# A change to a kernel

A Trainium2 kernel in Tile. Each change is traced through the code before it is run; then its result is given, and at the end why.

## The inputs

From the reference program:

~~~python
D_MODEL = 2048
BATCH = 1
SEQ = 256
DEPTH = 1
GRID_W = 64
CTX_LEN = 256
DA_HEADS = 8
DA_DH = 64
DA_DV = 2 * DA_DH
GLA_HEADS = 4
GLA_DK = 128
GLA_DV = 256
GLA_RANK = 16
GLA_TAU = 16.0
GLA_CHUNK = 64
PEER_HEADS = 8
PEER_NKEYS = 128
PEER_NEXP = PEER_NKEYS * PEER_NKEYS
PEER_DQ = 256
PEER_TOPK = 16
PEER_TOK_BLOCK = 128
Q_BLOCK = 128
ROPE_BASE = 10000.0
EPS = 1e-6
DA_QK_W = DA_HEADS * 2 * DA_DH
DA_V_W = DA_HEADS * DA_DV
GLA_QK_W = GLA_HEADS * GLA_DK
GLA_V_W = GLA_HEADS * GLA_DV
IN_WIDTHS = (DA_QK_W, DA_QK_W, DA_V_W, GLA_QK_W, GLA_QK_W, GLA_V_W, GLA_V_W, 2 * GLA_RANK, D_MODEL, D_MODEL)
IN_W = sum(IN_WIDTHS)
kernel_name = 'hybrid_diffattn_gla_peer_dit_block'
_drawn_inputs = setup_inputs
def setup_inputs(seed: int = 0) -> dict:
    key = jax.random.key(seed)
    ks = list(jax.random.split(key, 32))
    nrm = lambda shape, s: jax.random.normal(ks.pop(), shape, jnp.float32) * s
    D = D_MODEL
    return {
        'x': nrm((BATCH, SEQ, D), 1.0),
        'c': nrm((BATCH, D), 1.0),
        'ctx': nrm((BATCH, CTX_LEN, D), 1.0),
        'c_ctx': nrm((D,), 1.0),
        'ada_w': nrm((DEPTH, D, 6 * D), 0.5 * D ** -0.5),
        'ada_b': nrm((DEPTH, 6 * D), 0.01),
        'norm1_g': 1.0 + nrm((DEPTH, D), 0.02),
        'norm2_g': 1.0 + nrm((DEPTH, D), 0.02),
        'w_in': nrm((DEPTH, D, IN_W), D ** -0.5),
        'da_qn_g': 1.0 + nrm((DEPTH, DA_DH), 0.02),
        'da_kn_g': 1.0 + nrm((DEPTH, DA_DH), 0.02),
        'da_lam_q1': nrm((DEPTH, DA_DH), 0.1),
        'da_lam_k1': nrm((DEPTH, DA_DH), 0.1),
        'da_lam_q2': nrm((DEPTH, DA_DH), 0.1),
        'da_lam_k2': nrm((DEPTH, DA_DH), 0.1),
        'da_subln_g': 1.0 + nrm((DEPTH, DA_DV), 0.02),
        'gla_w2_f': nrm((DEPTH, GLA_RANK, GLA_QK_W), GLA_RANK ** -0.5),
        'gla_b_f': nrm((DEPTH, GLA_QK_W), 0.1),
        'gla_w2_b': nrm((DEPTH, GLA_RANK, GLA_QK_W), GLA_RANK ** -0.5),
        'gla_b_b': nrm((DEPTH, GLA_QK_W), 0.1),
        'gla_norm_g': 1.0 + nrm((DEPTH, GLA_DV), 0.02),
        'w_br_a': nrm((DEPTH, DA_V_W, D), DA_V_W ** -0.5),
        'w_br_b': nrm((DEPTH, GLA_V_W, D), GLA_V_W ** -0.5),
        'w_out': nrm((DEPTH, D, D), D ** -0.5),
        'peer_wq': nrm((DEPTH, D, PEER_HEADS * PEER_DQ), D ** -0.5),
        'peer_keys': nrm((DEPTH, PEER_HEADS, 2, PEER_NKEYS, PEER_DQ // 2), (PEER_DQ // 2) ** -0.5),
        'peer_u': nrm((DEPTH, PEER_NEXP, D), D ** -0.5),
        'peer_v': nrm((DEPTH, PEER_NEXP, D), 1.0),
    }
def setup_inputs(seed=0):
    import zlib
    import numpy as np
    out = dict(_drawn_inputs(seed))
    spreads = {}
    factors = {'norm1_g': 4.56,
     'da_qn_g': 8.0,
     'da_kn_g': 8.0,
     'da_lam_q1': 8.0,
     'da_lam_k1': 7.496,
     'da_lam_q2': 200.0,
     'da_lam_k2': 4.628,
     'da_subln_g': 180.339,
     'gla_b_f': 5.594,
     'gla_b_b': 5.371,
     'gla_norm_g': 18.993,
     'norm2_g': 21.846}
    for name, (base, spread) in spreads.items():
        noise = np.random.default_rng([zlib.crc32(name.encode()), seed]).standard_normal(out[name].shape)
        drawn = base * np.exp(spread * noise) if base else spread * noise
        out[name] = __import__('jax').numpy.asarray(drawn.astype(out[name].dtype))
    for name, factor in factors.items():
        out[name] = (out[name] * factor).astype(out[name].dtype)
    return out
~~~

## The kernel

This version passes the check below. Parts that the changes do not touch are left out, as marked.

~~~python
from contextlib import ExitStack
import concourse.bass as bass
import concourse.tile as tile
from concourse import mybir
from concourse._compat import with_exitstack
F32 = mybir.dt.float32
F32R = mybir.dt.float32r
U32 = mybir.dt.uint32
AF = mybir.ActivationFunctionType
OP = mybir.AluOpType
AX = mybir.AxisListType
PSUM = bass.MemoryType.PSUM
DRAM = bass.MemoryType.DRAM
D = 2048
T = 256
KT = 16
# ... lines 17 to 26 left out
class Stream:
    def __init__(self, nc, pool, blocks, nraw, nsplit, look, on_pool=(), whole=()):
        self.nc, self.pool, self.blocks, self.on_pool, self.whole = nc, pool, blocks, on_pool, whole
# ... lines 30 to 33 left out
    def later(self, f):
        self.pend.append(f)
    def flush(self):
        while self.pend:
            self.pend.pop(0)()
    def load_to(self, n):
        while self.d < min(n, len(self.blocks)):
            r = self.pool.tile([128, 1024], F32, name="wraw", bufs=self.nraw)
            self.nc.sync.dma_start(r, self.blocks[self.d])
            self.raw[self.d] = r
            self.d += 1
    def next(self):
        nc = self.nc
        while self.s < min(self.i + self.look, len(self.blocks)):
            self.load_to(self.s + self.nraw)
            r = self.raw.pop(self.s)
            if self.s in self.whole:
                self.parts[self.s] = (r, None)
                self.s += 1
                continue
            hi = self.pool.tile([128, 1024], F32R, name="whi", bufs=self.nsplit)
            lo = self.pool.tile([128, 1024], F32R, name="wlo", bufs=self.nsplit)
            nc.scalar.activation(hi, r, AF.Copy)
            e = nc.gpsimd if self.s in self.on_pool else nc.vector
            e.tensor_tensor(lo, r, hi.bitcast(F32), OP.subtract)
            self.parts[self.s] = (hi, lo)
            self.s += 1
        self.load_to(self.s + self.nraw)
        p = self.parts.pop(self.i)
        self.i += 1
        self.flush()
        return p
class Jobs:
    def __init__(self):
        self.lanes = {}
    def add(self, lane, gen, wait=1):
        self.lanes.setdefault(lane, []).append([wait, gen])
    def tick(self, n=1):
        for lane in list(self.lanes.values()):
            if lane:
                j = lane[0]
                j[0] -= n
                if j[0] <= 0:
                    try:
                        j[0] = next(j[1]) or 1
                    except StopIteration:
                        lane.pop(0)
# ... lines 81 to 87 left out
def block_kernel(ctx, tc, a, out, dbg=None):
    nc = tc.nc
    ctx.enter_context(tc.manual_schedule())
    V, S, G, PE = nc.vector, nc.scalar, nc.gpsimd, nc.tensor
    cst = ctx.enter_context(tc.tile_pool(name="cst", bufs=1))
    wpool = ctx.enter_context(tc.tile_pool(name="wpool", bufs=1))
    dram = ctx.enter_context(tc.tile_pool(name="dram", bufs=1, space=DRAM))
    wa, br = (lambda i: [a["w_a"][2 * i], a["w_a"][2 * i + 1]]), (lambda i: [a["w_br"][i]])
    blocks, on_pool = [], set()
    for i in range(49 + NGA):
        if i == 0 or (i < 25 and i % 3 != 0) or (25 <= i < 49 and (i - 25) % 6 < 3):
            on_pool |= {len(blocks) + 1} if i < 25 and i % 3 == 1 else {len(blocks), len(blocks) + 1}
        blocks += wa(i)
    for m in range(16):
        if m + NGA < 16:
            blocks += wa(49 + m + NGA)
        on_pool |= {len(blocks), len(blocks) + 2}
# ... lines 105 to 111 stand in the diff
    ccols = cst.tile([128, 2, KT], F32)
    nc.sync.dma_start(ccols, a["ccols"])
    K0 = cst.tile([128, C_END0], F32)
    ident = K0[:, C_ID:C_ID + 128]
    eps = cst.tile([128, 1], F32)
    V.memset(eps, EPS)
    one = cst.tile([128, 1], F32)
    V.memset(one, 1.0)
    def rsqrt(pool, v, shape, name, ytag=None, ttag=None):
        y = pool.tile(shape, F32, name=name + "y", tag=ytag or name + "y", bufs=1)
        t = pool.tile(shape, F32, name=name + "t", tag=ttag or name + "t", bufs=1)
        S.activation(t, v, AF.Ln, bias=eps[:, 0:1])
        S.activation(y, t, AF.Exp, scale=-0.5)
        V.scalar_tensor_tensor(t, v, EPS, y, op0=OP.add, op1=OP.mult)
        V.scalar_tensor_tensor(t, t, -0.5, y, op0=OP.mult, op1=OP.mult)
        V.scalar_tensor_tensor(y, t, 1.5, y, op0=OP.add, op1=OP.mult)
        return y
    def explog():
        S.preload_act_table_set("natural_log_exp_and_others")
    def split(hi, lo, x):
        S.activation(hi, x, AF.Copy)
        V.tensor_tensor(lo, x, hi.bitcast(F32), OP.subtract)
    nlam = cst.tile([128, 1], F32)
# ... lines 135 to 140 stand in the diff
    pst = ExitStack()
    ps = pst.enter_context(tc.tile_pool(name="ps1", bufs=1, space=PSUM))
    def sp(name):
        return ps.tile([128, 512], F32, name="sp", bufs=5)
# ... lines 145 to 150 stand in the diff
        nc.sync.dma_start(K0, a["consts0"])
        gs1 = p0.tile([128, KT, 2], F32)
        ada1 = p0.tile([128, 32, 2], F32)
        o2048 = p0.tile([128, 128], F32)
        G.memset(o2048, 1.0 / 2048)
        xs = p0.tile([128, KT, 512], F32)
        sc = p0.tile([128, 2, KT], F32)
        cm = p0.tile([128, KT, 128], F32R)
        G.memset(cm.bitcast(F32), 0.0)
# ... lines 160 to 165 stand in the diff
        V.tensor_tensor(cm[:, :, 2:4].rearrange("p k c -> p c k"), sc,
                        cm[:, :, 0:2].bitcast(F32).rearrange("p k c -> p c k"), OP.subtract)
        ss = sp("ss")
        acols = sp("acols")[:, 0:64].rearrange("p (a b) -> p a b", b=2)
        rows, normed = {}, [0]
        tot = p0.tile([128, 512], F32)
        def cols_job(g):
            r = rows.pop(g)
            for j in range(4):
                PE.matmul(acols[:, 4 * g + j, :], r[0:4, j * 128:(j + 1) * 128],
                          K0[0:4, C_SEL:C_SEL + 2], start=True, stop=True)
            yield 1
            c = slice(4 * g, 4 * g + 4)
            V.tensor_tensor(ada1[:, c], acols[:, c],
                            P[:, P_ADAB:P_ADAB + 32][:, c, None].to_broadcast([128, 4, 2]), OP.add)
            if g >= 4:
                k0 = 4 * g - 16
                V.scalar_tensor_tensor(gs1[:, k0:k0 + 4], ada1[:, c], 1.0,
                                       P[:, P_N1 + k0:P_N1 + k0 + 4][:, :, None].to_broadcast([128, 4, 2]),
                                       op0=OP.add, op1=OP.mult)
                jobs.add("h", h_job(k0), 1)
        def h_job(k0):
            while normed[0] < k0 + 4:
                yield 1
            for n in range(6):
                if n < 4:
                    k = k0 + n
# ... lines 193 to 195 left out
                if 1 <= n < 5:
                    S.activation(H[:, 0, k0 + n - 1], xs[:, k0 + n - 1], AF.Copy)
                if n >= 2:
                    k = k0 + n - 2
                    V.tensor_tensor(H[:, 1, k], xs[:, k], H[:, 0, k].bitcast(F32), OP.subtract)
                yield 1
        def norm_job():
            for k in range(0, KT, 4):
                nc.sync.dma_start(xs[:, k:k + 4, 0:256], a["ctx_t"][:, k:k + 4])
                nc.sync.dma_start(xs[:, k:k + 4, 256:512], a["x_t"][:, k:k + 4])
                yield 1
            yield 2
            for k in range(KT):
                if k == 0:
                    S.activation(tot, xs[:, 0], AF.Square)
                else:
                    sq = p0.tile([128, 512], F32, name="sq", bufs=2)
                    S.activation(sq, xs[:, k], AF.Square)
                    G.tensor_tensor(tot, tot, sq, OP.add)
                yield 1
            PE.matmul(ss, o2048, tot, start=True, stop=True)
            yield 1
            rstd = rsqrt(p0, ss, [128, 512], "n1")
            yield 2
            for k in range(0, KT, 2):
                G.tensor_tensor(xs[:, k:k + 2], xs[:, k:k + 2],
                                rstd[:, None, :].to_broadcast([128, 2, 512]), OP.mult)
                normed[0] = k + 2
                yield 1
        def lam_job():
            lamv = p0.tile([128, 4, 64], F32, name="lamv", tag="sq", bufs=2)
            nc.sync.dma_start(lamv, a["lam"][None].to_broadcast([128, 4, 64]))
            yield 4
            lsum = p0.tile([128, 2], F32)
            for i in range(2):
                V.scalar_tensor_tensor(lamv[:, 2 * i], lamv[:, 2 * i], 1.0, lamv[:, 2 * i + 1],
                                       op0=OP.mult, op1=OP.mult, accum_out=lsum[:, i:i + 1])
            S.activation(lsum, lsum, AF.Exp)
            V.tensor_tensor(nlam, lsum[:, 1:2], lsum[:, 0:1], OP.subtract)
# ... lines 235 to 238 left out
        for g in (0, 4, 1, 5, 2, 6, 3, 7):
            acc = ps.tile([128, 512], F32, name="acc", bufs=3)
            for q in range(8):
                hi, lo = A.next()
                for j in range(2):
                    k = q * 2 + j
                    c = slice(j * 512, (j + 1) * 512)
                    if lo is None:
                        PE.matmul(acc[0:4], cf[:, k], hi[:, c], start=False, stop=(k == KT - 1))
                    else:
                        PE.matmul(acc, cm[:, k], hi[:, c], start=(k == 0), stop=False)
                        PE.matmul(acc, cm[:, k], lo[:, c], start=False, stop=(k == KT - 1))
                jobs.tick()
            rows[g] = p0.tile([4, 512], F32, name="rows", bufs=1)
            S.activation(rows[g], acc[0:4], AF.Copy)
            jobs.add("cols", cols_job(g), 1)
        W.load_to(3)
        jobs.drain()
    if dbg:
        dbg("H", H.bitcast(F32).rearrange("p a k t -> p (a k t)"))
        if dbg.upto == 0:
            pst.close()
            mid.close()
            return
    yst = ExitStack()
    ypool = yst.enter_context(tc.tile_pool(name="ypool", bufs=1))
    o256 = ypool.tile([128, 128], F32)
    V.memset(o256, 1.0 / 256)
    YA = ypool.tile([128, 2, 8, 256], F32R)
    glr = ypool.tile([32, 512], F32)
    in2 = ExitStack()
    handoff = yst.enter_context(tc.tile_pool(name="handoff", bufs=1))
    ade = []
# ... lines 272 to 281 stand in the diff
                ade.append((cb, i, q, r))
                if len(ade) > 2:
                    ada2_sum(*ade.pop(0))
                yield wait[i % len(wait)]
            while ade:
                ada2_sum(*ade.pop(0))
                yield 1
        c = slice(i0, i1)
        V.tensor_tensor(gcols[:, c], gpart[:, c, 0], gpart[:, c, 1], OP.add)
        V.tensor_tensor(gcols[:, c], gcols[:, c], P[:, P_ADAB + 32:P_ADAB + 96][:, c], OP.add)
    def ada2_sum(cb, i, q, r):
        V.scalar_tensor_tensor(r, r, 1.0, cb, op0=OP.mult, op1=OP.mult, accum_out=gpart[:, i, q:q + 1])
    def product(c0, n, out_, rhs=None, nk=KT):
        acc = ps.tile([128, 512], F32, name="acc", bufs=3)
        for k in range(nk):
            if k % 8 == 0:
                hi, lo = W.next()
            h = hi[:, (k % 8) * 128:(k % 8) * 128 + 128]
            l = lo[:, (k % 8) * 128:(k % 8) * 128 + 128]
            src = H if rhs is None else rhs
            mh, ml = src[:, 0, k, c0:c0 + n], src[:, 1, k, c0:c0 + n]
            PE.matmul(acc[:, :n], h, mh, start=(k == 0), stop=False)
            PE.matmul(acc[:, :n], h, ml, start=False, stop=False)
            PE.matmul(acc[:, :n], l, mh, start=False, stop=(k == nk - 1))
            if (k + 1) % (1024 // n) == 0:
                jobs.tick()
        W.later(lambda: out_(acc))
    def da_values(pool, vt, vh, vl):
        p = sp("vt")
        for b in range(4):
            PE.transpose(p[:, b * 128:(b + 1) * 128], vt[:, b * 128:(b + 1) * 128], ident)
        yield 1
        S.activation(vh, p, AF.Copy)
        yield 1
        V.tensor_tensor(vl, p, vh.bitcast(F32), OP.subtract)
        yield
    def newton(t, v, y):
        V.scalar_tensor_tensor(t, v, EPS, y, op0=OP.add, op1=OP.mult)
        V.scalar_tensor_tensor(t, t, -0.5, y, op0=OP.mult, op1=OP.mult)
        V.scalar_tensor_tensor(y, t, 1.5, y, op0=OP.add, op1=OP.mult)
    def da_head(pool, j, tq, sq, sk, vh, vl):
        psk = sp("ssk")
        PE.matmul(psk, K[:, C_B64:C_B64 + 128], sk, start=True, stop=True)
        psq = sp("ssq")[:, 0:4]
        for b in range(2):
            PE.matmul(psq[:, 2 * b:2 * b + 2], sq[:, b * 128:(b + 1) * 128], K[:, C_BLK2:C_BLK2 + 2],
# ... lines 328 to 333 left out
        for v, y, t in ((psk, rk, tk_), (psq, rq, tq_)):
            S.activation(t, v, AF.Ln, bias=eps[:, 0:1])
# ... lines 336 to 341 left out
        V.tensor_scalar(rq, rq, 0.125, None, op0=OP.mult)
# ... lines 343 to 345 left out
        V.tensor_tensor(sw, sw, K[:, C_SIN:C_SIN + 256][:, None, :].to_broadcast([128, 2, 256]), OP.mult)
        yield 1
        V.tensor_tensor(xq, xq, K[:, C_COS:C_COS + 256][:, None, :].to_broadcast([128, 2, 256]), OP.mult)
# ... lines 349 to 353 left out
        ah = pool.tile([128, 4, 256], F32R, name="ah", bufs=1)
        al = pool.tile([128, 4, 256], F32R, name="al", bufs=1)
        sc, pt = {}, {}
        def scores(b):
            for m in range(2):
                s = sc[b, m] = sp("s")
                PE.matmul(s, tq[m * 64:m * 64 + 64, 512 + b * 128:640 + b * 128],
                          tq[m * 64:m * 64 + 64, 0:512], start=True, stop=True)
        def maxima(b):
            for m in range(2):
                V.reduce_max(mx[:, 2 * b + m:2 * b + m + 1], sc[b, m], axis=AX.X)
            c = slice(2 * b, 2 * b + 2)
            V.scalar_tensor_tensor(mx[:, c], mx[:, c], -1.0, rq[:, c], op0=OP.mult, op1=OP.mult)
        def exps(b):
            pt[b] = pool.tile([128, 2, 512], F32, name="pt", bufs=2)
            for m in range(2):
                i = 2 * b + m
                S.activation(pt[b][:, m], sc[b, m], AF.Exp, bias=mx[:, i:i + 1], scale=rq[:, i:i + 1],
                             accum_out=z[:, i:i + 1])
# ... lines 373 to 378 left out
        def turn(b):
            p = sp("at")
            for k in range(4):
                PE.transpose(p[:, k * 128:(k + 1) * 128], pt[b][:, 0, k * 128:(k + 1) * 128], ident)
# ... lines 383 to 393 left out
        p0 = turn(0)
        yield 1
        exps(1)
        c0, c1 = slice(0, 128), slice(128, 256)
        S.activation(ah[:, :, c0], p0, AF.Copy)
        yield 1
        combine(1)
        V.tensor_tensor(al[:, :, c0], p0, ah[:, :, c0].bitcast(F32), OP.subtract)
# ... lines 402 to 404 left out
        S.activation(ah[:, :, c1], p1, AF.Copy)
        yield 1
        V.tensor_tensor(al[:, :, c1], p1, ah[:, :, c1].bitcast(F32), OP.subtract)
        jobs.add("db", da_out(pool, j, ah, al, vh, vl), 1)
        yield
    def da_out(pool, j, ah, al, vh, vl):
        o = sp("o")[:, 0:256]
        for k in range(4):
            c = slice(k * 128, (k + 1) * 128)
            PE.matmul(o, vh[:, c], ah[:, k], start=(k == 0), stop=False)
            PE.matmul(o, vh[:, c], al[:, k], start=False, stop=False)
            PE.matmul(o, vl[:, c], ah[:, k], start=False, stop=(k == 3))
        yield 1
        so = pool.tile([128, 256], F32, name="so", bufs=1)
        S.activation(so, o, AF.Square)
        og = pool.tile([128, 256], F32, name="og", bufs=1)
        S.activation(og, o, AF.Copy, scale=sub8[:, 0:1])
        yield 1
        pm = sp("om")[:, 0:256]
        PE.matmul(pm, o128, so, start=True, stop=True)
# ... lines 425 to 428 left out
        S.activation(t, pm, AF.Ln, bias=eps[:, 0:1])
        S.activation(y, t, AF.Exp, scale=-0.5)
        V.tensor_scalar(v, pm, EPS, FMAX, op0=OP.add, op1=OP.min)
# ... lines 432 to 434 left out
        V.scalar_tensor_tensor(y, t, 1.5, y, op0=OP.add, op1=OP.mult)
        V.tensor_tensor(og, og, y, OP.mult)
        yield 1
        S.activation(YA[:, 0, j], og, AF.Copy)
        yield 1
        V.tensor_tensor(YA[:, 1, j], og, YA[:, 0, j].bitcast(F32), OP.subtract)
        yield
    ev = handoff
    def da_units(pool, j):
        t = {}
        def v_out(acc):
            vt = ev.tile([128, 512], F32, name="vt", bufs=2)
            S.activation(vt, acc, AF.Copy)
# ... lines 448 to 451 left out
        def k_out(acc):
# ... lines 453 to 455 left out
            S.activation(t["sk"], acc, AF.Square)
            S.activation(t["tq"][:, 0:512], acc, AF.Copy, scale=P[:, P_KG:P_KG + 1])
        def q_out(acc):
            t["sq"] = pool.tile([128, 256], F32, name="sq", bufs=2)
            S.activation(t["sq"], acc[:, 0:256], AF.Square)
            S.activation(t["tq"][:, 512:768], acc[:, 0:256], AF.Copy, scale=P[:, P_QG:P_QG + 1])
            jobs.add("da", da_head(pool, j, t["tq"], t["sq"], t["sk"], t["vh"], t["vl"]), 1)
        product(0, 512, v_out)
        product(0, 512, k_out)
        product(256, 256, q_out)
    def gla_head(pool, h, kt, qt, vts, gr):
# ... lines 467 to 471 left out
        def values(u):
            pv[u] = sp("vn")
            for b in range(4):
                PE.transpose(pv[u][:, b * 128:(b + 1) * 128], vts[u][:, b * 128:(b + 1) * 128], ident)
        def values_copy(u):
            S.activation(vn[:, :, u * 128:(u + 1) * 128], pv[u].rearrange("p (b v) -> p b v", b=4), AF.Copy)
        def gate_in(d):
            z[d] = sp("z")
            PE.matmul(z[d], w2[:, d, h * 128:(h + 1) * 128], glr, start=True, stop=True)
        def gate_exp(d):
            e[d] = big("e", "X")
            S.activation(e[d], z[d], AF.Abs, bias=bcol[d])
# ... lines 484 to 487 left out
        def gate_ln(d):
            S.activation(e[d], e[d], AF.Ln, bias=one[:, 0:1])
        def gate_sum(d):
            V.tensor_tensor(la[d], la[d], e[d], OP.subtract)
            bt[d] = pool.tile([128, 512], F32, name="bt", bufs=2)
            r = slice(None, None, 1 if d == 0 else -1)
            V.tensor_tensor_scan(bt[d][:, r], KG[:, C_SMF:C_SMF + 512], la[d][:, r], 0.0, op0=OP.mult, op1=OP.add)
        qi, ki, ks, dec = {}, {}, {}, {}
        def decays(d):
# ... lines 497 to 501 left out
            ks[d] = big("k_st", "X")
# ... lines 503 to 505 left out
            V.tensor_tensor(ks[d].rearrange("p (c t) -> p c t", c=8), last.to_broadcast([128, 8, 64]), b3,
                            OP.subtract)
# ... lines 508 to 515 left out
        def inner(d):
            if d == 0:
                att[0] = sp("att").rearrange("p (d b i) -> p d b i", d=2, b=2)
            for b in range(2):
                c = slice(b * 128, (b + 1) * 128)
                PE.matmul(att[0][:, d, b], ki[d][:, c], qi[d][:, c], start=True, stop=True)
        def inner_mask():
            for d in range(2):
                m = KG[:, (C_MF, C_MB)[d]:(C_MF, C_MB)[d] + 128].bitcast(U32)
                V.copy_predicated(am[:, d], m[:, None, :].to_broadcast([128, 2, 128]), att[0][:, d])
            V.tensor_tensor(am[:, 0], am[:, 0], am[:, 1], OP.add)
        kn, pk = {}, {}
        def turn(d):
            pk[d] = sp("kn")
            for b in range(4):
                c = slice(b * 128, (b + 1) * 128)
                PE.transpose(pk[d][:, c], ks[d][:, c], ident)
        def turn_copy(d):
            kn[d] = big("kn", "Y")
            S.activation(kn[d], pk[d], AF.Copy)
        order = {0: list(range(8)), 1: [3, 2, 1, 0, 7, 6, 5, 4]}
        states, cur, pst_ = {0: {}, 1: {}}, {}, {}
        def state_mm(d, i0):
            p = pst_[d, i0] = [sp("st") for _ in range(2)]
# ... lines 540 to 551 left out
                new = pool.tile([128, 256], F32, name="S", bufs=10)
# ... lines 553 to 616 left out
        o = sp("go")
        first = True
        for u in range(2):
            for b in range(2):
                PE.matmul(o[:, u * 256 + b * 128:u * 256 + b * 128 + 128], vn[:, 2 + b, u * 128:(u + 1) * 128],
                          am[:, 0, b], start=first, stop=False, skip_group_check=True)
                first = False
            for d in range(2):
                for c in range(4):
                    PE.matmul(o[:, u * 256 + c * 64:u * 256 + c * 64 + 64],
                              states[d][4 + c][:, u * 128:(u + 1) * 128], qi[d][:, c * 64:c * 64 + 64],
                              start=False, stop=(d == 1 and c == 3), skip_group_check=True)
        yield 1
        so = big("gso", "X")
        S.activation(so, o, AF.Square)
# ... lines 632 to 636 left out
        pm = sp("gm")[:, 0:256]
# ... lines 638 to 642 left out
        S.activation(t, pm, AF.Ln, bias=eps[:, 0:1])
        S.activation(y, t, AF.Exp, scale=-0.5)
        yield 1
        newton(t, pm, y)
        V.tensor_tensor(og, og, y[:, None, :].to_broadcast([128, 2, 256]), OP.mult)
        yield 1
        yh, yl = (YB[:, i, 2 * h:2 * h + 2] for i in range(2))
        S.activation(yh, og, AF.Copy)
        yield 1
        V.tensor_tensor(yl, og, yh.bitcast(F32), OP.subtract)
        yield
    def gla_units(h, start):
        t = {"v": []}
        def k_out(acc):
            t["k"] = ev.tile([128, 512], F32, name="kt", bufs=2)
            S.activation(t["k"], acc, AF.Copy)
        def v_out(acc):
            vt = ev.tile([128, 512], F32, name="vt", bufs=2)
            S.activation(vt, acc, AF.Copy)
            t["v"].append(vt)
        def q_out(acc):
            t["q"] = ev.tile([128, 256], F32, name="qt", bufs=2)
            S.activation(t["q"], acc[:, 0:256], AF.Copy, scale=128.0 ** -0.5)
            t["r"] = ev.tile([128, 2, 256], F32, name="gr", bufs=2)
        def r_out(u, acc):
            S.activation(t["r"][:, u], acc[:, 0:256], AF.Copy)
            if u:
                S.activation(t["r"], t["r"], AF.Silu)
                explog()
                start(h, t["k"], t["q"], t["v"], t["r"])
        product(0, 512, k_out)
        product(0, 512, v_out)
        product(0, 512, v_out)
        product(256, 256, q_out)
        product(256, 256, lambda acc: r_out(0, acc))
        product(256, 256, lambda acc: r_out(1, acc))
    explog()
    with tc.tile_pool(name="dapool", bufs=1) as pool:
# ... lines 681 to 687 left out
        product(0, 512, lambda acc: S.activation(glr, acc[0:32], AF.Copy))
        for j in range(8):
            da_units(pool, j)
        held = []
        gla_units(0, lambda *t: held.append(t))
        W.flush()
# ... lines 694 to 716 left out
    def gate(m):
        def out_(acc):
            GA[m] = gapool.tile([128, 256], F32, name="ga", bufs=NGA + 2)
            S.activation(GA[m], acc[:, 0:256], AF.Copy)
        product(256, 256, out_)
# ... lines 722 to 724 left out
    if dbg:
        dbg("YA", YA.bitcast(F32).rearrange("p a k t -> p (a k t)"))
        dbg("YB", YB.bitcast(F32).rearrange("p a k t -> p (a k t)"))
        dbg("gcols", gcols[:, 0:NADA2])
        if dbg.upto == 1:
            in2.close()
            pst.close()
            yst.close()
            mid.close()
            return
    in2.close()
# ... lines 736 to 751 stand in the diff
                S.activation(ga, ga, AF.Sigmoid)
                t["z"] = pool.tile([128, 256], F32, name="zt", bufs=2)
                V.tensor_tensor(t["z"], acc[:, 0:256], ga, OP.mult)
            def g_out(acc, t=t):
                t["g"] = pool.tile([128, 256], F32, name="gb", bufs=2)
                S.activation(t["g"], acc[:, 0:256], AF.Sigmoid)
            def b_out(acc, m=m, t=t):
                V.tensor_tensor(t["g"], acc[:, 0:256], t["g"], OP.mult)
                V.tensor_tensor(t["z"], t["z"], t["g"], OP.add)
                split(H[:, 0, m, 0:256], H[:, 1, m, 0:256], t["z"])
            product(0, 256, a_out, YA, 8)
            product(256, 256, g_out)
# ... lines 764 to 839 stand in the diff
    A0 = act_a.tile([128, 128 - NB, T], F32)
    tst = ExitStack()
    tk = tst.enter_context(tc.tile_pool(name="tk", bufs=1))
    keys = tk.tile([128, 16, 128], F32)
    nc.scalar.dma_start(keys, a["keys_t"])
    top = tk.tile([128, 2, 128], F32)
    I1 = tk.tile([128, 2, 128], F32)
    I2 = tk.tile([128, 2, 128], F32)
    io16 = K0[:, C_IOTA:C_IOTA + 16]
    def best16(vals, idx, x):
        V.max(vals[:, 0:8], x)
        V.max_index(idx[:, 0:8], vals[:, 0:8], x)
        V.match_replace(out=x, in_to_replace=vals[:, 0:8], in_values=x, imm_value=-FMAX)
        V.max(vals[:, 8:16], x)
        V.max_index(idx[:, 8:16], vals[:, 8:16], x)
    def score(h, q):
        p = sp("sc")
# ... lines 857 to 862 left out
        S.activation(s.rearrange("p a k -> p (a k)"), p, AF.Copy)
        jobs.add("route", route(h, s), 1)
        yield
    def route(h, s):
        for b in range(2):
# ... lines 868 to 875 left out
            V.tensor_tensor(cand, v[:, 0][:, :, None].to_broadcast([128, 16, 16]),
                            v[:, 1][:, None, :].to_broadcast([128, 16, 16]), OP.add)
# ... lines 878 to 886 left out
            for i, dst in ((0, I1), (1, I2)):
                oh = tk.tile([128, 16, 16], F32, name="oh", bufs=2)
                V.tensor_tensor(oh, pf[:, i][:, :, None].to_broadcast([128, 16, 16]),
                                io16[:, None, :].to_broadcast([128, 16, 16]), OP.is_equal)
                V.tensor_tensor(oh, oh, il[:, i][:, None, :].to_broadcast([128, 16, 16]), OP.mult)
                V.reduce_sum(dst[:, b, 16 * h:16 * h + 16], oh, axis=AX.X)
                yield 1
    def weigh():
# ... lines 895 to 898 left out
        V.tensor_tensor(t4, t4, m[:, :, :, None].to_broadcast([128, 2, 8, 16]), OP.subtract)
# ... lines 900 to 903 left out
        V.reduce_sum(z, t4, axis=AX.X)
        V.reciprocal(z, z)
        V.tensor_tensor(t4, t4, z[:, :, :, None].to_broadcast([128, 2, 8, 16]), OP.mult)
        yield 3
        p = sp("tt")
        p2 = sp("tt")
        for b in range(2):
            PE.transpose(p[:, b * 128:(b + 1) * 128], I1[:, b], ident)
            PE.transpose(p[:, 256 + b * 128:256 + (b + 1) * 128], I2[:, b], ident)
            PE.transpose(p2[:, b * 128:(b + 1) * 128], top[:, b], ident)
        S.activation(I1T, p[:, 0:256], AF.Copy)
        S.activation(I2T, p[:, 256:512], AF.Copy)
        S.activation(GT, p2[:, 0:256], AF.Copy)
        yield
    for h in range(8):
        qs = []
        def q_out(acc, h=h, qs=qs):
            q = tk.tile([128, 256], F32, name="q", bufs=4)
            S.activation(q, acc[:, 0:256], AF.Copy)
            qs.append(q)
# ... lines 924 to 931 stand in the diff
    A1 = None
    pool = None
    park = dram.tile([(G1 - G0) // 2, 128, 512], F32)
    def act(i, n=1):
        t, j = (A0, i) if i < 128 - NB else (A1, i - 128 + NB)
        return t[:, j:j + n].rearrange("p a t -> p (a t)")
    def experts_in(i0, out_):
        acc = ps.tile([128, 512], F32, name="acc", bufs=3)
        for i in range(2):
            o = acc[:, i * 256:(i + 1) * 256]
            for k in range(KT):
                if k % 8 == 0:
                    hi, lo = W.next()
                c = slice((k % 8) * 128, (k % 8) * 128 + 128)
                PE.matmul(o, hi[:, c], H2[:, 0, k], start=(k == 0), stop=False)
                PE.matmul(o, hi[:, c], H2[:, 1, k], start=False, stop=False)
                PE.matmul(o, lo[:, c], H2[:, 0, k], start=False, stop=(k == KT - 1))
                if k % 4 == 3:
                    jobs.tick()
        W.later(lambda: out_(i0, acc))
# ... lines 952 to 969 left out
    def gains(pool, n):
        oh1, oh2, gp = {}, {}, {}
        def marks1(t0):
            oh1[t0] = pool.tile([128, n, 128], F32, name="oh1", bufs=3)
            V.tensor_tensor(oh1[t0], iota[:, None, :].to_broadcast([128, n, 128]),
                            I1T[:, t0:t0 + n][:, :, None].to_broadcast([128, n, 128]), OP.is_equal)
        def marks2(t0):
            oh2[t0] = pool.tile([128, n, 128], F32, name="oh2", bufs=2)
            for t in range(n):
                G.tensor_scalar(oh2[t0][:, t], iota, I2T[:, t0 + t:t0 + t + 1], None, op0=OP.is_equal)
                S.activation(oh1[t0][:, t], oh1[t0][:, t], AF.Copy, scale=GT[:, t0 + t:t0 + t + 1])
        def join(t0):
            o1, o2 = oh1.pop(t0), oh2.pop(t0)
            p = gp[t0] = sp("G")[:, 0:n * 128].rearrange("p (t i) -> p t i", t=n)
            for t in range(n):
                PE.matmul(p[:, t], o2[:, t], o1[:, t], start=True, stop=True)
        def apply(t0):
            p = gp.pop(t0)
# ... lines 988 to 992 left out
        for m in range(T // n + 3):
            for f, lag in ((marks1, 0), (apply, 3), (join, 2), (marks2, 1)):
                if 0 <= m - lag < T // n:
# ... lines 996 to 999 left out
    W.flush()
# ... lines 1001 to 1003 left out
    A1 = act_b.tile([128, NB, T], F32)
    with tc.tile_pool(name="gpool", bufs=1, side="right") as pool:
        jobs.add("gains", gains(pool, 2))
        for i in range(G0, G1, 2):
            experts_in(i, out_park)
        W.flush()
        jobs.drain()
    with tc.tile_pool(name="lpool", bufs=1, side="right") as pool:
        jobs.add("fetch", fetch())
        for i in range(G1, 128, 2):
            experts_in(i, out_last)
        W.flush()
    h2st.close()
# ... lines 1017 to 1027 stand in the diff
        lo = pool.tile([128, T], F32R, name="alo", bufs=3)
        split(hi, lo, act(i))
        parts[i] = (hi, lo)
    part(0)
    for i in range(128):
        if i + 1 < 128:
            part(i + 1)
# ... lines 1035 to 1055 stand in the diff
    c = np.ascontiguousarray
    def ktiles(w):
        n = w.shape[1] // 128
        return w.reshape(-1, 8, 128, n, 128).transpose(3, 0, 2, 1, 4).reshape(n, -1, 128, 1024)
    def cols(v):
        return v.reshape(-1, 128).T
    r = {}
    ada = A["ada_w"][0]
    r["ada1"] = c(ada[:, :4096].reshape(8, 2, 128, 2, 4, 512).transpose(4, 3, 0, 2, 1, 5).reshape(64, 128, 1024))
    r["ada2"] = c(ada[:, 4096:].T.reshape(64, 128, 2048))
    w = A["w_in"][0]
    at, offs = 0, {}
    for nme, n in (("dq", 1024), ("dk", 1024), ("dv", 1024), ("gq", 512), ("gk", 512), ("gv", 1024),
                   ("gr", 1024), ("glr", 32), ("ga", 2048), ("gb", 2048)):
        offs[nme] = at
        at += n
    starts = [offs["glr"]]
    for j in range(8):
        starts += [offs[n] + 128 * j for n in ("dv", "dk", "dq")]
    for h in range(4):
        starts += [offs["gk"] + 128 * h, offs["gv"] + 256 * h, offs["gv"] + 256 * h + 128,
                   offs["gq"] + 128 * h, offs["gr"] + 256 * h, offs["gr"] + 256 * h + 128]
    starts += [offs["ga"] + 128 * m for m in range(16)] + [offs["gb"] + 128 * m for m in range(16)]
# ... lines 1079 to 1094 stand in the diff
    r["params"] = c(np.concatenate([
        cols(A["norm1_g"][0]), cols(A["norm2_g"][0]), cols(A["ada_b"][0]), two(A["da_qn_g"][0]),
        two(A["da_kn_g"][0]), cols(A["da_subln_g"][0]), cols(A["gla_b_f"][0]), cols(A["gla_b_b"][0]),
        cols(A["gla_norm_g"][0])], 1))
    k0, k, kg = (np.zeros((128, n), np.float32) for n in (C_END0, C_END, C_END2))
    p = np.arange(128)
    k0[:, C_ID:C_ID + 128] = np.eye(128)
    k0[:, C_IOTA:C_IOTA + 128] = p[None]
    k0[:, C_SEL:C_SEL + 2] = p[:, None] % 2 == np.arange(2)[None]
    same = p[:, None] // 64 == p[None] // 64
    k[:, C_B64:C_B64 + 128] = same / 64
    kg[:, C_MF:C_MF + 128] = same & (p[None] >= p[:, None])
    kg[:, C_MB:C_MB + 128] = same & (p[None] <= p[:, None])
    k[:, C_BLK2:C_BLK2 + 2] = (p[:, None] // 64 == np.arange(2)[None]) / 64
    kg[:, C_SMF:C_SMF + 512] = np.arange(512) % 64 != 0
    f = np.float32
    inv = f(10000.0) ** (-np.arange(0, 32, 2, dtype=f) / f(32))
    t = np.arange(256)
    pos = np.stack([t // 64, t % 64]).astype(f)
    ang = pos[(p % 64) // 32] * inv[p % 16][:, None]
    k[:, C_COS:C_COS + 256] = np.cos(ang)
    k[:, C_SIN:C_SIN + 256] = np.sin(ang) * np.where(p % 32 < 16, -1, 1)[:, None]
# ... lines 1117 to 1130 stand in the diff
~~~

## The check

Each version is built for the chip and then run in the instruction-level simulator with its race detector on. The run must end, and the outputs must be finite and agree with the reference within bounds. A version can fail by a data race, a semaphore race, a deadlock, NaN or inf, wrong values, a read of memory that it has not written, or a refusal by the build. The simulator fills memory that was never written with NaN and refuses most reads of bytes that still belong to an earlier tile. Tile gives a tile its slot at its first write; tiles of one tag take their slots in the order in which the code first writes them, while other ready work may be reordered; a deadlock over slots is found when the kernel is built.

## Change 1, to the kernel above

~~~diff
--- before.py
+++ after.py
@@ -105,7 +105,7 @@
         blocks += br(2 * m) + wa(65 + m) + br(2 * m + 1)
     blocks += [a["w_o"][i] for i in range(32)]
     on_pool |= set(range(len(blocks), len(blocks) + 32 + 2 * G0))
-    blocks += ([a["w_q"][i] for i in range(32)] + [a["u"][i] for i in range(256)]
+    blocks += ([a["w_q"][i] for i in (0, 2, 1, *range(3, 32))] + [a["u"][i] for i in range(256)]
                + [a["v"][i, :, q * 1024:(q + 1) * 1024] for i in range(128) for q in range(2)])
     W = Stream(nc, wpool, blocks, 3, 3, 2, on_pool)
     jobs = Jobs()
@@ -135,6 +135,7 @@
     mid = ExitStack()
     hpool = mid.enter_context(tc.tile_pool(name="hpool", bufs=1))
     H = hpool.tile([128, 2, KT, 512], F32R)
+    scd = dram.tile([16, 128], F32)
     P = hpool.tile([128, P_END], F32)
     gcols = hpool.tile([128, 64], F32)
     gpart = hpool.tile([128, 64, 2], F32)
@@ -145,6 +146,8 @@
     with ExitStack() as st:
         p0 = st.enter_context(tc.tile_pool(name="p0", bufs=1))
         whole = {i for i in range(64) if i % 8 in (2, 5)}
+        crow = p0.tile([16, 128], F32, name="crow", tag="sq", bufs=2)
+        nc.scalar.dma_start(crow, a["c_row"])
         A = Stream(nc, p0, [a["ada1"][i] for i in range(64)], 5, 4, 3, (), whole)
         A.load_to(5)
         nc.sync.dma_start(P, a["params"])
@@ -160,6 +163,8 @@
         cf = p0.tile([128, KT, 4], F32)
         G.memset(cf, 0.0)
         S.activation(sc, ccols, AF.Silu)
+        S.activation(crow, crow, AF.Silu)
+        nc.scalar.dma_start(scd, crow)
         explog()
         V.tensor_copy(cf[:, :, 0:2].rearrange("p k c -> p c k"), sc)
         S.activation(cm[:, :, 0:2].rearrange("p k c -> p c k"), sc, AF.Copy)
@@ -272,10 +277,7 @@
     def ada2_job(apool, i0, i1, wait):
         for q in range(2):
             cb = apool.tile([128, 1024], F32, name="cb")
-            nc.sync.dma_start(cb, a["c_row"][None, q * 1024:(q + 1) * 1024].to_broadcast([128, 1024]))
-            yield 2
-            S.activation(cb, cb, AF.Silu)
-            explog()
+            nc.sync.dma_start(cb, scd.rearrange("a b -> (a b)")[None, q * 1024:(q + 1) * 1024].to_broadcast([128, 1024]))
             for i in range(i0, i1):
                 r = apool.tile([128, 1024], F32, name="a2", bufs=3)
                 nc.sync.dma_start(r, a["ada2"][i, :, q * 1024:(q + 1) * 1024])
@@ -736,16 +738,9 @@
     ap2 = ExitStack()
     jobs.add("ada", ada2_job(ap2.enter_context(tc.tile_pool(name="apool2", bufs=1)), NADA2, 64, (5,)))
     with tc.tile_pool(name="mpool", bufs=1) as pool:
-        gT = pool.tile([16, 128], F32)
-        gd = dram.tile([2, 16, 128], F32)
         for m in range(16):
             if m + NGA < 16:
                 gate(m + NGA)
-            if m == 1:
-                p = sp("gT")
-                PE.transpose(p[0:16, 0:128], gcols[:, 0:16], ident)
-                S.activation(gT, p[0:16, 0:128], AF.Copy)
-                nc.sync.dma_start(gd[0], gT)
             t = {}
             def a_out(acc, m=m, t=t):
                 ga = GA.pop(m)
@@ -764,76 +759,55 @@
             product(0, 256, b_out, YB, 8)
         W.flush()
         jobs.drain()
-        p = sp("gT")
-        PE.transpose(p[0:16, 0:128], gcols[:, 48:64], ident)
-        gT2 = pool.tile([16, 128], F32)
-        S.activation(gT2, p[0:16, 0:128], AF.Copy)
-        nc.sync.dma_start(gd[1], gT2)
     ap2.close()
     yst.close()
-    x2d = dram.tile([128, 2, D], F32)
+    x2d = dram.tile([128, KT, T], F32)
     tab = ctx.enter_context(tc.tile_pool(name="tab", bufs=1, side="right"))
     h2st = ExitStack()
     hp2 = h2st.enter_context(tc.tile_pool(name="hp2", bufs=1, side="right"))
     I1T = tab.tile([128, T], F32)
     I2T = tab.tile([128, T], F32)
     GT = tab.tile([128, T], F32)
+    g2 = tab.tile([128, KT], F32)
     H2 = hp2.tile([128, 2, KT, T], F32R)
+    V.tensor_copy(g2, gcols[:, 48:64])
     with tc.tile_pool(name="xpool", bufs=1) as pool:
-        x2 = pool.tile([128, 2, D], F32)
-        nc.scalar.dma_start(x2, a["x"].rearrange("b p d -> p b d"))
-        g1b = pool.tile([128, D], F32)
-        nc.scalar.dma_start(g1b, gd[0].rearrange("a b -> (a b)")[None].to_broadcast([128, D]))
+        x2 = pool.tile([128, KT, T], F32)
+        nc.scalar.dma_start(x2, a["x_t"])
         gs2 = pool.tile([128, KT], F32)
         V.scalar_tensor_tensor(gs2, gcols[:, 32:48], 1.0, P[:, P_N2:P_N2 + 16], op0=OP.add, op1=OP.mult)
-        ssq = pool.tile([128, 2, 4], F32)
-        for n in range(4):
-            acc = [sp("wo") for _ in range(2)]
-            for q in range(8):
-                hi, lo = W.next()
-                for j in range(2):
-                    k = q * 2 + j
-                    h, l = hi[:, j * 512:(j + 1) * 512], lo[:, j * 512:(j + 1) * 512]
-                    for b in range(2):
-                        zh, zl = (H[:, i, k, b * 128:(b + 1) * 128] for i in range(2))
-                        PE.matmul(acc[b], zh, h, start=(k == 0), stop=False)
-                        PE.matmul(acc[b], zh, l, start=False, stop=False)
-                        PE.matmul(acc[b], zl, h, start=False, stop=(k == KT - 1))
-            def x_out(n=n, acc=acc):
-                for b in range(2):
-                    c = slice(n * 512, n * 512 + 512)
-                    t = pool.tile([128, 512], F32, name="t", bufs=2)
-                    V.tensor_tensor(t, acc[b], g1b[:, c], OP.mult)
-                    V.tensor_tensor(x2[:, b, c], x2[:, b, c], t, OP.add)
-                    S.activation(t, x2[:, b, c], AF.Square, accum_out=ssq[:, b, n:n + 1])
-            W.later(x_out)
+        o2048 = pool.tile([128, 128], F32)
+        V.memset(o2048, 1.0 / 2048)
+        tot = pool.tile([128, T], F32)
+        sq = {}
+        def x_out(m, acc):
+            V.scalar_tensor_tensor(x2[:, m], acc[:, 0:256], gcols[:, m:m + 1], x2[:, m], op0=OP.mult, op1=OP.add)
+            if m == 0:
+                S.activation(tot, x2[:, m], AF.Square)
+            else:
+                sq[m] = pool.tile([128, T], F32, name="sq", bufs=2)
+                S.activation(sq[m], x2[:, m], AF.Square)
+                if m < KT - 1:
+                    G.tensor_tensor(tot, tot, sq[m], OP.add)
+        for m in range(KT):
+            product(0, 256, lambda acc, m=m: x_out(m, acc))
         W.flush()
-        nc.sync.dma_start(x2d, x2)
-        ms = pool.tile([128, 2], F32)
-        V.reduce_sum(ms, ssq, axis=AX.X)
-        V.tensor_scalar(ms, ms, 1.0 / D, None, op0=OP.mult)
-        rs = rsqrt(pool, ms, [128, 2], "n2")
-        xn = pool.tile([128, 2, D], F32)
-        for b in range(2):
-            for q in range(4):
-                c = slice(q * 512, q * 512 + 512)
-                V.tensor_scalar(xn[:, b, c], x2[:, b, c], rs[:, b:b + 1], None, op0=OP.mult)
-        hts = {}
+        nc.scalar.dma_start(x2d, x2)
+        ss = sp("ss")[:, 0:256]
+        PE.matmul(ss, o2048, tot, start=True, stop=False)
+        PE.matmul(ss, o2048, sq[KT - 1], start=False, stop=True)
+        rs = rsqrt(pool, ss, [128, T], "n2")
+        hs = {}
         for k in range(KT + 1):
             if k < KT:
-                if k % 2 == 0:
-                    p = sp("xt")
-                pk = p[:, (k % 2) * 256:(k % 2) * 256 + 256]
-                for b in range(2):
-                    PE.transpose(pk[:, b * 128:(b + 1) * 128], xn[:, b, k * 128:(k + 1) * 128], ident)
-                t = hts[k] = pool.tile([128, 256], F32, name="ht", bufs=3)
-                V.tensor_scalar(t, pk, gs2[:, k:k + 1], gcols[:, 16 + k:17 + k], op0=OP.mult, op1=OP.add)
-                S.activation(H2[:, 0, k], t, AF.Copy)
+                hs[k] = pool.tile([128, T], F32, name="hs", bufs=3)
+                V.scalar_tensor_tensor(hs[k], x2[:, k], gs2[:, k:k + 1], rs, op0=OP.mult, op1=OP.mult)
+                S.activation(H2[:, 0, k], hs[k], AF.Identity, bias=gcols[:, 16 + k:17 + k])
             if k > 0:
-                V.tensor_tensor(H2[:, 1, k - 1], hts.pop(k - 1), H2[:, 0, k - 1].bitcast(F32), OP.subtract)
+                V.scalar_tensor_tensor(H2[:, 1, k - 1], hs.pop(k - 1), gcols[:, 15 + k:16 + k],
+                                       H2[:, 0, k - 1].bitcast(F32), op0=OP.add, op1=OP.subtract)
     mid.close()
     if dbg:
-        dbg("x2", x2d.rearrange("p a d -> p (a d)"))
         dbg("h2", H2.bitcast(F32).rearrange("p a k t -> p (a k t)"))
     NB = 32
     act_a = ctx.enter_context(tc.tile_pool(name="act_a", bufs=1))
@@ -924,8 +898,20 @@
             if len(qs) == 2:
                 jobs.limit("route", 4)
                 jobs.add("score", score(h, qs))
-        for i in range(2):
-            product(0, 256, q_out, H2)
+        if h == 0:
+            acc = [ps.tile([128, 512], F32, name="acc", bufs=3)[:, 0:256] for i in range(2)]
+            for k0 in (0, 8):
+                w = [W.next() for i in range(2)]
+                for k in range(8):
+                    c = slice(k * 128, (k + 1) * 128)
+                    for i, (hi, lo) in enumerate(w):
+                        PE.matmul(acc[i], hi[:, c], H2[:, 0, k0 + k], start=(k0 + k == 0), stop=False)
+                        PE.matmul(acc[i], lo[:, c], H2[:, 0, k0 + k], start=False, stop=False)
+                        PE.matmul(acc[i], hi[:, c], H2[:, 1, k0 + k], start=False, stop=(k0 + k == KT - 1))
+            W.later(lambda acc=acc, q_out=q_out: [q_out(o) for o in acc])
+        else:
+            for i in range(2):
+                product(0, 256, q_out, H2)
     W.flush()
     jobs.limit("score", 0)
     jobs.add("route", weigh())
@@ -1017,11 +1003,9 @@
     pst.close()
     ps = ctx.enter_context(tc.tile_pool(name="ps2", bufs=1, space=PSUM))
     pool = ctx.enter_context(tc.tile_pool(name="vpool", bufs=1, side="right"))
-    acc = [[ps.tile([128, 512], F32, name=f"y{b}{n}") for n in range(4)] for b in range(2)]
-    xr = pool.tile([128, 2, D], F32)
-    nc.scalar.dma_start(xr, x2d)
-    gb = pool.tile([128, D], F32)
-    nc.scalar.dma_start(gb, gd[1].rearrange("a b -> (a b)")[None].to_broadcast([128, D]))
+    acc = [ps.tile([128, 512], F32, name=f"y{n}")[:, c:c + 256] for n in range(8) for c in (0, 256)]
+    x2 = pool.tile([128, KT, T], F32)
+    nc.scalar.dma_start(x2, x2d)
     parts = {}
     def part(i):
         hi = pool.tile([128, T], F32R, name="ahi", bufs=3)
@@ -1035,21 +1019,15 @@
         ah, al = parts.pop(i)
         for q in range(2):
             hi, lo = W.next()
-            for b in range(2):
-                c = slice(b * 128, (b + 1) * 128)
-                for j in range(2):
-                    o, d = acc[b][2 * q + j], slice(j * 512, (j + 1) * 512)
-                    PE.matmul(o, ah[:, c], hi[:, d], start=(i == 0), stop=False)
-                    PE.matmul(o, ah[:, c], lo[:, d], start=False, stop=False)
-                    PE.matmul(o, al[:, c], hi[:, d], start=False, stop=(i == 127))
-    for n in range(4):
-        c = slice(n * 512, (n + 1) * 512)
-        for b in range(2):
-            t = pool.tile([128, 512], F32, name="yt", bufs=2)
-            V.tensor_tensor(t, acc[b][n], gb[:, c], OP.mult)
-            e = G if b else V
-            e.tensor_tensor(t, t, xr[:, b, c], OP.add)
-            nc.sync.dma_start(out[b, :, c], t)
+            for m in range(8 * q, 8 * q + 8):
+                c = slice((m % 8) * 128, (m % 8) * 128 + 128)
+                for n, (w, m_) in enumerate(((hi, ah), (hi, al), (lo, ah))):
+                    PE.matmul(acc[m], w[:, c], m_, start=(i == 0 and n == 0 and m % 2 == 0),
+                              stop=(i == 127 and n == 2), skip_group_check=True)
+                if i == 127:
+                    y = pool.tile([128, T], F32, name="y", bufs=4)
+                    V.scalar_tensor_tensor(y, acc[m], g2[:, m:m + 1], x2[:, m], op0=OP.mult, op1=OP.add)
+                    nc.sync.dma_start(out[m], y)
 def layout(i):
     import numpy as np
     A = {k: np.asarray(v) for k, v in i.items()}
@@ -1079,16 +1057,15 @@
     w = np.concatenate([w[:, s:s + 128] for s in starts], 1)
     r["w_a"] = c(ktiles(w).reshape(162, 128, 1024))
     r["w_br"] = c(np.stack([ktiles(A["w_br_a"][0])[:, 0], ktiles(A["w_br_b"][0])[:, 0]], 1).reshape(32, 128, 1024))
-    r["w_o"] = c(A["w_out"][0].reshape(8, 2, 128, 4, 512).transpose(3, 0, 2, 1, 4).reshape(32, 128, 1024))
+    r["w_o"] = c(ktiles(A["w_out"][0]).reshape(32, 128, 1024))
     r["w_q"] = c(ktiles(A["peer_wq"][0]).reshape(32, 128, 1024))
     r["u"] = c(A["peer_u"][0].reshape(128, 128, 2, 8, 128).transpose(0, 2, 4, 3, 1).reshape(256, 128, 1024))
     r["v"] = c(A["peer_v"][0].reshape(128, 128, 2048))
     r["keys_t"] = c(A["peer_keys"][0].reshape(16, 128, 128).transpose(2, 0, 1))
-    r["x"] = c(A["x"][0].reshape(2, 128, 2048))
     r["x_t"] = c(A["x"][0].T.reshape(16, 128, 256).transpose(1, 0, 2))
     r["ctx_t"] = c(A["ctx"][0].T.reshape(16, 128, 256).transpose(1, 0, 2))
     r["ccols"] = c(np.stack([cols(A["c"][0]), cols(A["c_ctx"])], 1))
-    r["c_row"] = c(A["c"][0])
+    r["c_row"] = c(A["c"][0].reshape(16, 128))
     r["lam"] = c(np.stack([A[n][0] for n in ("da_lam_q1", "da_lam_k1", "da_lam_q2", "da_lam_k2")]))
     r["w2f"], r["w2b"] = c(A["gla_w2_f"][0]), c(A["gla_w2_b"][0])
     two = lambda v: np.concatenate([v, v])[:, None]
@@ -1117,14 +1094,15 @@
     r["consts0"], r["consts"], r["consts2"] = k0, k, kg
     return r
 def kernel(**inputs):
+    import numpy as np
     import concourse.bacc as bacc
     from concourse.bass_utils import run_bass_kernel_spmd
     arrays = layout(inputs)
     nc = bacc.Bacc("TRN2", target_bir_lowering=False, num_devices=1)
     a = {n: nc.dram_tensor(n, v.shape, mybir.dt.from_np(v.dtype), kind="ExternalInput").ap()
          for n, v in arrays.items()}
-    out = nc.dram_tensor("out", (2, 128, D), F32, kind="ExternalOutput").ap()
+    out = nc.dram_tensor("out", (KT, 128, T), F32, kind="ExternalOutput").ap()
     with tile.TileContext(nc) as tc:
         block_kernel(tc, a, out)
     r = run_bass_kernel_spmd(nc, [arrays], core_ids=[0])
-    return r.results[0]["out"].reshape(1, T, D)
+    return np.ascontiguousarray(r.results[0]["out"].reshape(D, T).T).reshape(1, T, D)
~~~

### Trace

1. The diff, hunk by hunk.
 - `w_q` blocks are streamed in order 0, 2, 1, 3, 4, ...
 - `scd`, a DRAM tile [16,128], is new. `crow` [16,128] in `p0` joins tag "sq" (bufs=2), is loaded, goes through Silu and is stored to `scd`.
 - `ada2_job` broadcasts `scd` into `cb`; its Silu, `explog()` and `yield 2` go.
 - `gT`, `gT2`, `gd` and their transposes go.
 - `x2d` becomes [128,16,256]; `g2` [128,16] enters `tab`.
 - The output projection is transposed: `product` (PSUM tag "acc"), `x_out`, `tot`, tag "sq", then `ss`, `rs`, `hs`, `H2`.
 - Query head h == 0 interleaves two accumulators.
 - The final stage has `acc` from pool `ps2`, names `y0`..`y7`, and new loops writing `out[m]`.
 - `layout` and `kernel` change `w_o`, `c_row`, `x` and the output shape.

2. `crow`: is its slot safe beside `sq` and `lamv`? It is written first by `nc.scalar.dma_start(crow, a["c_row"])`, rewritten by the Silu, and read last by `nc.scalar.dma_start(scd, crow)`. Two slots of max size 2 KiB exist, and nothing in its chain waits on a later "sq" tile. The slot returns when the store ends.

3. `scd` readers: flat element 128*a+b is `c[128*a+b]`, since `c_row` is `A["c"][0].reshape(16, 128)`. The slice q*1024..(q+1)*1024 gives the old row. The removed Silu is replaced by the one on `crow`. The store and the broadcast load are on different queues, and the Trainium skill's DMA page says two DMAs are ordered only by a wait on the first one's completion; `scd` is a tile, so that dependency is tracked and the wait is generated. Removing `yield 2` alters only emission spacing.

4. `cb` has one slot: does q=1 overwrite a row still pending in `ade`? The line `while ade:` stands inside the q loop and empties the list first. The removed `explog()` undid the removed Silu, so no table set is left wrong by that pair.

5. Gates: `gT` was a row copy of `gcols[:, 0:16]`. Its replacement, `gcols[:, m:m + 1]`, is read after `jobs.drain()`, when both additions to `gcols` have been emitted. `V.tensor_copy(g2, gcols[:, 48:64])` precedes `mid.close()`, so the last columns survive. Closed.

6. Projection: `ktiles(w_out)` gives [16, 2, 128, 1024], 32 blocks, block 2m+kb. `product(0, 256, ...)` takes two blocks for each of 16 m, 32 in all, and reads `H[:, i, k, 0:256]`, where `split` put z. Output partitions are channels of tile m, matching `x_t` [128,16,256]. In `x_out`, in0 is PSUM and in1 is SBUF, so there is one PSUM tensor input; the per-partition scalar is SBUF.

7. Norm: m=0 writes `tot`; m=1..14 add `sq[m]` on GpSimd, with only SBUF operands; `sq[15]` goes into the second matmul. All 16 tiles are counted once. `o2048` of 1/2048 gives the mean on every partition, so `rs` is [128,256]. At k=1 the low half uses column 15+1=16 with `hs[0]`; at k=16, column 31 with `hs[15]`. Both match the high half's 16+k. `hs` needs two live tiles out of three slots. The xpool total falls, since `g1b` (8 KiB) and `xn` (16 KiB) leave.

8. Query head 0: pairs taken are blocks (0, 2) for k0=0, then (1, 3) for k0=8, so unit 0 gets 0 and 1, unit 1 gets 2 and 3. Could holding two parts exhaust three split slots? With the stream at index i, the first `next` splits to i+1, the second to i+2: three live. The third `next` splits i+3 into the slot of i, whose matmuls were emitted already. The two `acc` tiles sit in separate banks of tag "acc", bufs=3, so their `start=True` clears do not meet. The order closes this.

9. Final stage allocation: `acc = [ps.tile([128, 512], F32, name=f"y{n}")[:, c:c + 256] for n in range(8) for c in (0, 256)]`. Is one tile made per n and sliced twice? The element expression includes the `ps.tile` call and is evaluated for every (n, c), so 16 calls occur. Calls 0 and 1 both carry name `y0`, and likewise each later pair. `ps2` is opened with `bufs=1`, and no `bufs` is given here. A name serves as the tag, as in `sp`, which calls `ps.tile(..., name="sp", bufs=5)` repeatedly and gets a new tile each time. So `acc[0]` is the left half of a first `y0` tile, `acc[1]` the right half of a second, and the two share one slot. Eight slots, 16 KiB per partition, fill PSUM; sixteen whole-bank tiles could not fit.

10. Loop by hand. At i=0, q=0, m=0: three matmuls write `acc[0]`, which takes the only `y0` slot. At m=1: the first matmul writes `acc[1]`, the second `y0` tile, which now asks for that slot. The slot is free only after every access of the first `y0`. Those include the matmuls `PE.matmul(acc[m], ...)` for m=0 at i=1, at a middle trip such as i=64, and at i=127, then the read in `V.scalar_tensor_tensor(y, acc[m], g2[:, m:m + 1], x2[:, m], ...)`, which runs only under `if i == 127`.

11. Can ready work step around it? The matmul of m=0 at i=1 comes after m=1 at i=0 on the same engine, whose instructions `tc.manual_schedule()` keeps in the order in which the code writes them. Even with reordering, `acc[0]`'s later trips need later `W.next()` blocks. The split ring has three slots, so a part can be replaced only after its readers, which include the stuck m=1 matmul on `hi[:, 128:256]` of block 0. The cycle stands either way: the second `y0` waits for the release of the first, which waits for trips behind the second's first write. The old names `y{b}{n}` were distinct for all eight tiles, so this is new.

12. The intended arithmetic, briefly: `start` only for even m at i=0, n=0 would clear a shared bank once and let the odd half overwrite on clear bits, which would be sound if both halves were one tile. Tile m takes column (m%8)*128 of half q=m//8, matching the V layout. `out` [16,128,256] reshaped to (2048,256) and transposed gives [T,D]. These never come into play. vpool also shrinks by the 8 KiB of `gb`.

13. Weighing: nothing earlier in the diff fails. The slot cycle over `y0` is certain on every schedule and is met while the kernel is built, before any value is computed. The forecast is a deadlock over the `ps2` slots.

Verdict before the run: it deadlocks (chance of passing: 4 in 100).

### Result

The version deadlocked.

~~~text
DeadlockException: Deadlock detected!
Tile y0_21609 (needed by I-21643, InstMatmult from kernel.py::1025) is waiting for a slot of tag 'y0' (without tag= or offset=, a tile's tag is its name) of pool 'ps2' (bufs=1); all of that tag's slots are held by y0_21608.
Tile whi_21698 (needed by I-21700, InstActivation from kernel.py::56) is waiting for a slot of tag 'whi' (without tag= or offset=, a tile's tag is its name) of pool 'wpool' (bufs=3); all of that tag's slots are held by whi_21566, whi_21634, whi_21664.
Tile wraw_21702 (needed by I-21703, InstDMACopy from kernel.py::42) is waiting for a slot of tag 'wraw' (without tag= or offset=, a tile's tag is its name) of pool 'wpool' (bufs=3); all of that tag's slots are held by wraw_21570, wraw_21638, wraw_21668.
If the tiles on a line above must be live at the same time, raise bufs= for their tag or give some of them another tag.
  line 1105, in kernel: with tile.TileContext(nc) as tc:
~~~

## Trying a fix

Steps 9 to 11 found this fault: y0_21609, wanted by matmult I-21643, is the second y0 tile, and y0_21608 is the first, holding the one slot of tag y0 in ps2. The whi_21698 and wraw_21702 lines are the weight ring stalled behind it. One tile per name, sliced twice, is needed.

~~~diff
--- before.py
+++ after.py
@@ -1004,5 +1004,6 @@
     ps = ctx.enter_context(tc.tile_pool(name="ps2", bufs=1, space=PSUM))
     pool = ctx.enter_context(tc.tile_pool(name="vpool", bufs=1, side="right"))
-    acc = [ps.tile([128, 512], F32, name=f"y{n}")[:, c:c + 256] for n in range(8) for c in (0, 256)]
+    banks = [ps.tile([128, 512], F32, name=f"y{n}") for n in range(8)]
+    acc = [y[:, c:c + 256] for y in banks for c in (0, 256)]
     x2 = pool.tile([128, KT, T], F32)
     nc.scalar.dma_start(x2, x2d)
~~~

Eight tiles with eight names fill the eight banks, and each pair of halves shares one live tile, so no second y0 asks for a slot. The even half's first matmul clears the bank once; the odd half then overwrites on clear bits, since the tensor queue keeps program order. At i == 127 the even half is read before the odd half's last matmuls, but Tile serializes a bank between engines. Values not reached before remain the risk. Chance of passing: 85 in 100.

The patched version passed the check.

The run confirms that one tile per name, sliced twice, lets the build finish, and that the values then agree with the reference; nothing was run on a chip. The patch cures the fault for the check, adds no order beyond what the shared banks bring, and gives up no part of the change. The other printed comprehension over `ps.tile`, for query head 0, needs two of the three `acc` slots and needs no mending.

## Why change 1 failed

The rule that decides the case is printed in the message: without `tag=` or `offset=` a tile's tag is its name, and a tag has only `bufs` slots, here one. Tiles that must be live together therefore need different tags, which here means different names, or more slots. Before change 1 the names `y{b}{n}` protected these lines: all eight tiles had distinct names, so each had a slot of its own.

On a chip. The build stops while the instructions are being ordered, so no program exists and nothing reaches a chip.

The trace in hindsight. The trace's forecast of a deadlock was right, and steps 9 to 11 decided it. The message also confirms the inference of step 9 that a name serves as the tag. The patched version keeps the `scd` path, the transposed projection, the interleaved head 0 and the half-bank `start` rule, so the doubts weighed in steps 2 to 8 and 12 are settled for the check.

To carry over. When a change packs two accumulators into one PSUM bank, count how often the `ps.tile` call itself is evaluated: inside a comprehension over the slices it makes a new tile per slice, and when more tiles of one tag than its `bufs` must be live together, the build deadlocks.
